# A change to a kernel

A Trainium2 kernel in Tile. Each change is traced through the code before it is run; then its result is given, and at the end why.

## The inputs

From the reference program:

~~~python
D_MODEL = 1024
BATCH = 1
SEQ = 512
DEPTH = 2
N_MIXERS = 2
N_RWKV_LAYERS = (DEPTH + 1) // 2
N_DSA_LAYERS = DEPTH // 2
N_META = 16
D_FF = 2816
NORM_EPS = 1e-6
HEAD_DIM = 64
ROPE_DIM = HEAD_DIM // 4
ROPE_THETA = 500000.0
RWKV_HEADS = D_MODEL // HEAD_DIM
D_DECAY_LORA = 64
D_AAA_LORA = 64
D_GATE_LORA = 160
RWKV_LN_EPS = 64e-5
ATT_HEADS = D_MODEL // HEAD_DIM
ATT_KV_HEADS = 4
ATT_GROUP = ATT_HEADS // ATT_KV_HEADS
IDX_HEADS = 8
IDX_DIM = 64
TOPK_MAX = 256
Q_BLOCK = 128
ATT_Q_W = ATT_HEADS * HEAD_DIM
ATT_KV_W = ATT_KV_HEADS * HEAD_DIM
IDX_Q_W = IDX_HEADS * IDX_DIM
ATT_SPLITS = (ATT_Q_W, ATT_Q_W + ATT_KV_W, ATT_Q_W + 2 * ATT_KV_W,
              ATT_Q_W + 2 * ATT_KV_W + IDX_Q_W, ATT_Q_W + 2 * ATT_KV_W + IDX_Q_W + IDX_DIM)
ATT_IN_W = ATT_Q_W + 2 * ATT_KV_W + IDX_Q_W + IDX_DIM + IDX_HEADS
kernel_name = "hybrid_rwkv7_dsa_macaron"
_drawn_inputs = setup_inputs
def setup_inputs(seed: int = 0) -> dict:
    key = jax.random.key(seed)
    ks = jax.random.split(key, 32)
    f32 = jnp.float32
    def nrm(k, shape, scale):
        return jax.random.normal(k, shape, f32) * scale
    D = D_MODEL
    A = N_RWKV_LAYERS
    S = N_DSA_LAYERS
    return {
        "x": nrm(ks[0], (BATCH, SEQ, D), 1.0),
        "meta": nrm(ks[1], (N_META, D), 1.0),
        "norm_g": 1.0 + nrm(ks[2], (DEPTH, 3, D), 0.02),
        "ffn_w_in": nrm(ks[3], (DEPTH, 2, D, 2 * D_FF), D ** -0.5),
        "ffn_w_out": nrm(ks[4], (DEPTH, 2, D_FF, D), D_FF ** -0.5),
        "rk_mix": jax.random.uniform(ks[5], (A, 6, D), f32),
        "rk_w_r": nrm(ks[6], (A, D, D), D ** -0.5),
        "rk_w_k": nrm(ks[7], (A, D, D), D ** -0.5),
        "rk_w_v": nrm(ks[8], (A, D, D), D ** -0.5),
        "rk_w_o": nrm(ks[9], (A, D, D), D ** -0.5),
        "rk_w0": -0.6 + nrm(ks[10], (A, D), 0.3),
        "rk_w1": nrm(ks[11], (A, D, D_DECAY_LORA), D ** -0.5),
        "rk_w2": nrm(ks[12], (A, D_DECAY_LORA, D), 0.1 * D_DECAY_LORA ** -0.5),
        "rk_a0": nrm(ks[13], (A, D), 0.1),
        "rk_a1": nrm(ks[14], (A, D, D_AAA_LORA), D ** -0.5),
        "rk_a2": nrm(ks[15], (A, D_AAA_LORA, D), 0.1 * D_AAA_LORA ** -0.5),
        "rk_g1": nrm(ks[16], (A, D, D_GATE_LORA), D ** -0.5),
        "rk_g2": nrm(ks[17], (A, D_GATE_LORA, D), D_GATE_LORA ** -0.5),
        "rk_k_k": 0.85 + nrm(ks[18], (A, D), 0.05),
        "rk_k_a": 1.0 + nrm(ks[19], (A, D), 0.05),
        "rk_r_k": nrm(ks[20], (A, RWKV_HEADS, HEAD_DIM), 0.1),
        "rk_lnx_g": 1.0 + nrm(ks[21], (A, D), 0.02),
        "rk_lnx_b": nrm(ks[22], (A, D), 0.02),
        "at_w_in": nrm(ks[23], (S, D, ATT_IN_W), D ** -0.5),
        "at_q_g": 1.0 + nrm(ks[24], (S, HEAD_DIM), 0.02),
        "at_k_g": 1.0 + nrm(ks[25], (S, HEAD_DIM), 0.02),
        "at_w_o": nrm(ks[26], (S, ATT_Q_W, D), ATT_Q_W ** -0.5),
    }
def setup_inputs(seed=0):
    import zlib
    import numpy as np
    out = dict(_drawn_inputs(seed))
    spreads = {}
    factors = {'rk_w1': 5.015,
     'rk_w2': 4.946,
     'rk_k_k': 5.362,
     'rk_lnx_g': 3.678,
     'rk_lnx_b': 3.611,
     'at_q_g': 8.0,
     'at_k_g': 8.0}
    for name, (base, spread) in spreads.items():
        noise = np.random.default_rng([zlib.crc32(name.encode()), seed]).standard_normal(out[name].shape)
        drawn = base * np.exp(spread * noise) if base else spread * noise
        out[name] = __import__('jax').numpy.asarray(drawn.astype(out[name].dtype))
    for name, factor in factors.items():
        out[name] = (out[name] * factor).astype(out[name].dtype)
    return out
~~~

## The kernel

This version passes the check below. Parts that the changes do not touch are left out, as marked.

~~~python
import math
from contextlib import ExitStack, contextmanager
import numpy as np
import concourse.bass as bass
import concourse.tile as tile
from concourse import mybir
from concourse._compat import with_exitstack
F32 = mybir.dt.float32
F32R = mybir.dt.float32r
I32 = mybir.dt.int32
AF = mybir.ActivationFunctionType
OP = mybir.AluOpType
AX = mybir.AxisListType
D = 1024
DT = 8
# ... lines 16 to 27 left out
CH = 32
# ... lines 29 to 31 left out
NG, MIX, W0, A0, KK, KA, RK, LNG, LNB = 0, 48, 96, 104, 112, 120, 128, 136, 144
# ... lines 33 to 43 left out
def ffn_blocks(l, j, groups=(0, 4), part=None):
    win, wout = f"win{l}{j}", f"wout{l}{j}"
    out = []
    for g in range(*groups):
        f0, f1 = GROUPS[g]
        tiles = []
# ... lines 50 to 61 left out
def proj_steps():
# ... lines 63 to 72 left out
    for step in rest + [("g1", d) for d in range(DT)]:
# ... lines 74 to 78 left out
def proj_blocks():
    out = []
    for kind, *a in proj_steps():
# ... lines 82 to 87 left out
        elif kind == "g1":
            out += [blk("g1", a[0], m) for m in range(2)]
# ... lines 90 to 109 left out
def plan(stages=STAGES):
# ... lines 111 to 129 left out
    for p, k in zip(outs, ("keep", "again")):
# ... lines 131 to 133 left out
    assert all(units[5 + i] == units[ffns[2] + i] for i in AGAIN)
    order, early = [], 0
    for u, unit in enumerate(units):
# ... lines 137 to 142 left out
def unit_width(u):
    (_, _, c0, c1), at = u[-1]
    return at + c1 - c0
def pack(units, mats):
    wall, c = np.empty(128 * sum(unit_width(u) for u in units), np.float32), 0
    for u in units:
        w = unit_width(u)
        t = wall[c:c + 128 * w].reshape(128, w)
        for (key, k, c0, c1), at in u:
            t[:, at:at + c1 - c0] = mats[key][k * 128:(k + 1) * 128, c0:c1]
        c += 128 * w
    return wall
class Weights:
    def __init__(self, nc, pool, dram, wall, plan, raw_bufs, bufs, ahead):
# ... lines 157 to 159 left out
        self.raw_bufs, self.bufs, self.ahead = raw_bufs, bufs, ahead
        self.flat = [(i, p) for i, unit in enumerate(self.units) if self.kind[i] != "save" for p in unit]
# ... lines 162 to 165 left out
    def load(self):
# ... lines 167 to 169 left out
        r = self.pool.tile([128, 1024], F32, name="wraw", bufs=self.raw_bufs)
        c0 = int(self.start[u])
        self.nc.sync.dma_start(r[:, :n], self.wall[c0:c0 + 128 * n].rearrange("(p n) -> p n", n=n))
        self.raw[u] = r[:, :n]
    def round(self, last):
        n = len(self.units)
        while self.nhi <= min(last, n - 1):
            while self.nraw < min(self.nlo + self.raw_bufs, n):
# ... lines 178 to 183 left out
    def split(self, last):
        while self.nlo <= min(last, len(self.units) - 1):
# ... lines 186 to 210 left out
        u, (p, at) = self.flat[self.pos]
# ... lines 212 to 220 left out
class Clock:
# ... lines 222 to 227 left out
        self.slot, self.seen, self.free, self.count, self.bufs = {}, {}, {}, {}, {}
    def tile(self, ap, bufs):
        x = ap.tensor
        k = self.count[x.tag] = self.count.get(x.tag, -1) + 1
        self.slot[x.name] = (x.tag, k % bufs)
        self.bufs[x.tag] = bufs
# ... lines 234 to 238 left out
    def when(self, engine, ap, write):
        name = ap.tensor.name
        slot = self.slot.get(name, name)
# ... lines 242 to 246 left out
        p0, p1, c0, c1 = self.span(ap)
        t = self.free.get(slot, 0.0)
        for e in list_:
# ... lines 250 to 253 left out
            if (write or e[1]) and end > t and e[2] < p1 and p0 < e[3] and e[4] < c1 and c0 < e[5]:
                t = end
        return t, list_, (write, p0, p1, c0, c1, engine)
# ... lines 257 to 264 left out
    def add(self, engine, key, args, kw):
        aps = [a for a in (*args, *kw.values()) if hasattr(a, "tensor")]
        outs = [a for k, a in kw.items() if k in ("out", "accum_out")]
        outs += [] if "out" in kw else aps[:1]
        at = [self.when(engine, a, any(a is o for o in outs)) for a in aps]
        t = self.t
        start = max([t[engine]] + [x[0] for x in at])
        sizes = [int(np.prod(a.shape[1:])) for a in aps]
        if key == "dma_start":
            t[engine] = start + self.DMA_ISSUE
            t["dma"] = max(t["dma"], start) + 4 * sizes[0] * aps[0].shape[0] * self.DMA_BYTE
            end = max(t["dma"], start) + self.DMA
            at = [(x, l, (*p[:5], "dma")) for x, l, p in at]
        else:
            fixed, each = self.PRICE[engine]
            n = max(sizes)
            if engine == "tensor":
                n = max(sizes[0], aps[1].shape[-1])
                if aps[1].dtype == F32:
                    quarter = key == "matmul" and aps[1].shape[0] <= 64 and aps[1].shape[-1] <= 64
                    n *= 3 if quarter else 4 if key == "matmul" else 2
            table = next((a for a in args if a in (AF.Silu, AF.Exp, AF.Sigmoid)), None) if engine == "scalar" else None
            if table and table != self.table:
                self.table = table
                start += 1300
            end = t[engine] = start + fixed + n * each
            end += self.SIGNAL
            if self.chain and engine != "tensor":
                self.chain.ready = max(self.chain.ready, end)
        for _, list_, place in at:
            list_.append((end, *place))
            if len(list_) > 60:
                del list_[:30]
class Timed:
    def __init__(self, engine, name, clock):
        self.engine, self.name, self.clock = engine, name, clock
    def __getattr__(self, key):
        f = getattr(self.engine, key)
        def call(*args, **kw):
            r = f(*args, **kw)
            self.clock.add(self.name, key, args, kw)
# ... lines 306 to 313 left out
        self.pool, self.bufs, self.clock = pool, bufs, clock
    def tile(self, *args, **kw):
        t = self.pool.tile(*args, **kw)
        self.clock.tile(t, kw.get("bufs", self.bufs))
        return t
# ... lines 319 to 321 left out
class Lag:
# ... lines 323 to 334 left out
    def flush(self):
        while self.queue:
            self.tick()
class Split:
    def __init__(self, pool, n, r, name, bufs=1):
# ... lines 340 to 360 left out
        self.pairs, self.t0, self.tiles = pairs, r[0], {}
# ... lines 362 to 382 left out
CST = (("ident", 128), ("bd", 128), ("mask", 64), ("reset", 297), ("hsel", 2), ("causal", 128), ("cos", 80),
       ("sin", 80))
def constants():
    c = {"ident": np.eye(128), "bd": np.kron(np.eye(2), np.ones((64, 64)))}
    s, t = np.arange(CH)[:, None], np.arange(CH)[None, :]
# ... lines 388 to 398 left out
def trunk(ctx, tc, wall, plan, h0, vec, cstd, gqk, out, stop=None, gap=0.0, share=400.0, slack=200.0, fulls={}):
# ... lines 400 to 402 left out
    def tile_pool(name, bufs=1, **kw):
        with tc.tile_pool(name=name, bufs=bufs, **(kw if "space" in kw else dict(reuse_waits="tile", **kw))) as pool:
            yield Pool(pool, bufs, clock)
    consts = ctx.enter_context(tile_pool("consts"))
    wpool = ctx.enter_context(tile_pool("wpool"))
    work = ctx.enter_context(tile_pool("work", 2))
# ... lines 409 to 425 left out
    def load_constants(pool, *keys):
        c0 = 0
        for k, w in CST:
            if k in keys:
                cst[k] = pool.tile([128, w], F32, name=k)
                nc.gpsimd.dma_start(cst[k], cstd[:, c0:c0 + w])
            c0 += w
    load_constants(consts, "ident")
    ident = cst["ident"]
    nc.vector.tensor_scalar(vecs[:, QG:QG + 1], vecs[:, QG:QG + 1], -0.125, None, op0=OP.mult)
    nc.vector.tensor_scalar(vecs[:, OKA:OKA + 8], vecs[:, KA:KA + 8], -1.0, 1.0, op0=OP.mult, op1=OP.add)
# ... lines 437 to 442 left out
    def col(c):
        return vecs[:, c:c + 1]
    def bank():
        return psum.tile([128, 512], F32, name="acc", bufs=4)
    def bbank(tag="bg"):
        return psum.tile([128, 512], F32, name=tag, bufs={"bg": 3, "ry": 1}[tag])
# ... lines 449 to 455 left out
    def newton(y, x, it, a):
        nc.vector.tensor_scalar(it, x.bitcast(I32), 1, None, op0=OP.logical_shift_right)
        nc.vector.tensor_scalar(y.bitcast(I32), it, -1.0, 1597463007.0, op0=OP.mult, op1=OP.add)
        for _ in range(3):
            nc.vector.tensor_mul(a, x, y)
            nc.vector.scalar_tensor_tensor(a, a, -0.5, y, op0=OP.mult, op1=OP.mult)
            nc.vector.scalar_tensor_tensor(y, a, 1.5, y, op0=OP.add, op1=OP.mult)
            yield -500
    class Norm:
        def __init__(self, i, tag="bg"):
            self.gcol, self.tag = NG + 8 * i, tag
            self.ss, self.last, self.rstd = {}, {}, {}
        def add(self, d, r, lag=None):
            n = r[1] - r[0]
            hs = h[:, d, r[0]:r[1]]
            def square():
                if d == 0 or d == DT - 1:
                    t = work.tile([128, 272], F32, name="last" if d else "ss", bufs=2)
                    (self.last if d else self.ss)[r] = t
                else:
                    t = work.tile([128, 272], F32, name="tb", bufs=4)
                nc.scalar.activation(t[:, :n], hs, AF.Square)
                if 0 < d < DT - 1:
                    add = lambda: nc.vector.tensor_add(self.ss[r][:, :n], self.ss[r][:, :n], t[:, :n])
                    lag.later(1, add) if lag else add()
            lag.later(1, square) if lag else square()
        def stat(self, r, keep=True, hold=False):
# ... lines 483 to 488 left out
            for i, src in enumerate((self.ss[r], self.last[r])):
# ... lines 490 to 492 left out
            st = work.tile([128, 3, 4], F32, name="nst", bufs=1)
            it = work.tile([128, 4], I32, name="nsti", bufs=1)
            x, y, a = (st[:q, j, :nq] for j in range(3))
            nc.vector.tensor_scalar(x, p[:q, :nq], EPS, None, op0=OP.add)
            for _ in newton(y, x, it[:q, :nq], a):
                pass
            def spread():
# ... lines 500 to 504 left out
                if keep:
                    self.rstd[r] = work.tile([128, 272], F32, name="rstd", bufs=2)
# ... lines 507 to 511 left out
        def apply(self, d, r, dst):
            n = r[1] - r[0]
            nc.vector.scalar_tensor_tensor(dst, h[:, d, r[0]:r[1]], col(self.gcol + d), self.rstd[r][:, :n],
                                           op0=OP.mult, op1=OP.mult)
        def steps(self, X, r):
            n = r[1] - r[0]
            ts = {}
            for d in range(DT + 1):
                if d < DT:
                    ts[d] = work.tile([128, 288], F32, name="tb", bufs=4)
                    self.apply(d, r, ts[d][:, :n])
                if d:
                    split(*X.at(d - 1, r), ts[d - 1][:, :n])
# ... lines 525 to 527 left out
        def gain(self, d, X, r):
            hi, lo = X.at(d, r)
            hs, g = h[:, d, r[0]:r[1]], col(self.gcol + d)
            nc.scalar.activation(hi, hs, AF.Copy, scale=g)
            nc.vector.scalar_tensor_tensor(lo, hs, g, hi.bitcast(F32), op0=OP.mult, op1=OP.subtract)
# ... lines 533 to 536 left out
    def residual(m, r, p, c):
        s = slice(*r)
        nc.vector.scalar_tensor_tensor(h[:, m, s], p, c, h[:, m, s], op0=OP.mult, op1=OP.add)
    def ffn(l, j, r, X, HID, nxt=None, done=None, groups=(0, 4), norm=None, xdone=None, tanh=False,
# ... lines 541 to 544 left out
        def gate_up(pg, pu, f):
            g = work.tile([128, 288], F32, name="ta")
            t = work.tile([128, 288], F32, name="tb", bufs=4)
# ... lines 548 to 554 left out
            elif tanh:
                def double():
                    nc.vector.scalar_tensor_tensor(g[:, :n], g[:, :n], 1.0, pg[:, :n], op0=OP.add, op1=OP.mult)
                    nc.vector.tensor_mul(t[:, :n], g[:, :n], pu[:, :n])
                nc.scalar.activation(g[:, :n], pg[:, :n], AF.Tanh, scale=0.5)
# ... lines 560 to 565 left out
        def finish(m, p, last):
            residual(m, r, p[:, :n], 0.25 if tanh else 0.5)
            if last and nxt:
                nxt.add(m, r, lag)
            if last and done:
                done(m, r)
        for g in range(*groups):
            f0, f1 = GROUPS[g]
            fs = list(range(f0, f1))
            if part == "first":
                for f in range(2):
                    ps = [bank(), bank()] if f == 0 else [bbank(), bbank("ry")]
                    for p, m in zip(ps, (f, FT + f)):
# ... lines 579 to 594 left out
            elif g == 0:
                tiles = [m for f in (0, 1) for m in (f, FT + f)]
                ps = [bank() for _ in tiles]
                for d in range(DT):
                    for m, p in zip(tiles, ps):
# ... lines 600 to 602 left out
                    if norm:
                        norm.add(d, r)
# ... lines 605 to 633 left out
            for i, (f, m) in enumerate(first_tiles(f0, f1)):
# ... lines 635 to 645 left out
            for m in range(3, DT):
                p = bank()
                for f in range(f0, f1):
# ... lines 649 to 653 left out
                    if f == f0 + 1:
                        next(steps, None)
# ... lines 656 to 658 left out
    def beside(*gens):
        chains.extend(Chain(g) for g in gens)
        return chains[-len(gens)]
    def step(c):
        clock.chain = c
        x = next(c.gen, "end")
# ... lines 665 to 672 left out
    def run(main, name=""):
        full = fulls.get(name, FULL.get(name, 3000.0))
        for need in main:
            stuck = []
            while need:
# ... lines 678 to 684 left out
            while clock.t["tensor"] < end and max(clock.t["vector"], clock.t["scalar"]) < clock.t["tensor"] + full:
                c = next((c for c in chains if c not in stuck and c.ready + gap <= clock.t["tensor"]), None)
# ... lines 687 to 690 left out
    def drain():
        stuck = []
        while chains:
# ... lines 694 to 696 left out
    def early(main, norm, r, at=12, X=None, start=0, every=4, apart=0):
# ... lines 698 to 705 left out
        for i, c in enumerate(main):
# ... lines 707 to 711 left out
            if X and i >= start and i > at and not spread and (own.ready - 800 <= clock.t["tensor"] or i >= due):
                steps = steps or norm.steps(X(), r)
                mine(next, steps, None)
# ... lines 715 to 722 left out
    class Range:
        def __init__(self, r):
            self.r = r
            self.pad = 16 if r == A else 0
            self.n = r[1] - r[0] + self.pad
            self.nch = self.n // CH
            self.have = set()
            self.parts = [(0, 8, 32), (8, 9, 16)] if self.pad else [(0, 8, 32)]
            self.L, self.T = {}, {}
        def spread(self, dst, p, f, **kw):
            nc.scalar.activation(dst[:, :8], chunks(p[:, :256]), f, **kw)
            if self.pad:
                nc.scalar.activation(dst[:, 8, :self.pad], p[:, 256:], f, **kw)
    hnlast = consts.tile([128, DT, 1], F32, name="hnlast")
    def chunks(ap):
        return ap.rearrange("p (c t) -> p c t", t=CH)
    def proj(R, norm, pairs, core, ahead, park=None):
        r, pad, nch = R.r, R.pad, R.nch
        n = R.n - pad
        hn2 = [core.tile([128, 4, 1 + 288], F32, name="ynat", bufs=2) for _ in range(2)]
        hn = [hn2[d // 4][:, d % 4] for d in range(DT)]
        for i in range(2):
            if pad:
# ... lines 746 to 750 left out
        xx = [core.tile([128, 4, 288], F32, name="bu", bufs=2) for _ in range(2)]
        xm, slot, late = {}, {}, []
        def mix(i, d):
            x = work.tile([128, 288], F32, name="tb", bufs=4)
            nc.vector.scalar_tensor_tensor(x[:, :n], xx[d // 4][:, d % 4, :n], col(MIX + 8 * i + d),
                                           hn[d][:, 1:1 + n], op0=OP.mult, op1=OP.add)
# ... lines 757 to 763 left out
            while late and not queue:
# ... lines 765 to 773 left out
        def mixes(k):
            while k and queue and pairs.free:
# ... lines 776 to 780 left out
                if (i, d) == (5, 3) and park:
                    park.move(nc, core.tile([128, 2, 2, 256], F32R, name="bu", bufs=2))
                if i == 2 and pad and d % 4 == 3:
                    nc.scalar.activation(hnlast[:, d - 3:d + 1], hn2[d // 4][:, :, n:n + 1], AF.Copy)
                k -= 1
        def need(i, d):
            while (i, d) not in xm:
# ... lines 788 to 792 left out
        R.BKV = core.tile([128, DT, 9, 3, CH], F32, name="BKV")
        pa_ = core.tile([128, 2, DT, 297], F32, name="gm")
        R.P = pa_[:, 0].rearrange("p m (c t) -> p m c t", t=33)
        R.a = pa_[:, 1]
        R.sg = core.tile([128, 2, 288], F32, name="sg")
# ... lines 798 to 802 left out
        if pad:
            for t in (R.BKV[:, :, 8, 1:3, pad:], R.P[:, :, 8, 1 + pad:], R.a[:, :, n:288]):
# ... lines 805 to 808 left out
        def evac(key, m, p):
            if (key, m) == ("wr", 0):
                assert (5, 3) not in queue
                R.AR = core.tile([128, DT, 9, 2, CH], F32, name="AR")
                if pad:
                    nc.gpsimd.memset(R.AR[:, :, 8, 1, pad:], 0.0)
            dst = R.AR[:, m, :nch, 1] if key == "wr" else R.BKV[:, m, :nch, 1 if key == "wk" else 2]
            R.spread(dst, p, AF.Copy)
            R.have.add((key, m))
        def lora_end(key, p):
            x, src = (xw if key == "lw" else xa), p[:, :n]
            if key == "lw":
                t = work.tile([128, 288], F32, name="ta")
# ... lines 822 to 825 left out
        def decay(m):
            pw, pa = bbank(), bbank()
            for p, key, x in ((pw, "w2", xw), (pa, "a2", xa)):
                for i, w in enumerate(W.take(blk(key, 0, m))):
                    nc.tensor.matmul(p[:, :n], w, x, start=i == 0, stop=i == 1)
            y = R.P[:, m].rearrange("p c t -> p (c t)")[:, :33 * nch]
            R.spread(R.P[:, m, :nch, 1:33], pw[:, :n], AF.Sigmoid, bias=col(W0 + m))
            nc.scalar.activation(R.a[:, m, :n], pa[:, :n], AF.Sigmoid, bias=col(A0 + m))
            nc.vector.tensor_tensor_scan(y, cst["reset"][:, :33 * nch], y, 0.0, op0=OP.mult, op1=OP.add)
        def powers(kind, i):
            ms = slice(4 * i, 4 * i + 4)
            if kind == "E":
                for m in range(4 * i, 4 * i + 4):
                    nc.scalar.activation(R.BKV[:, m, :nch, 0], R.P[:, m, :nch, 1:33], AF.Exp, bias=up, scale=EHALF)
            else:
                nc.scalar.activation(R.P[:, ms, :nch], R.P[:, ms, :nch], AF.Sigmoid, bias=down, scale=-EHALF)
                R.have |= {("P", m) for m in range(4 * i, 4 * i + 4)}
        mixof = {"wk": 2, "lw": 1, "la": 4, "wv": 3, "wr": 0}
        ps, pl, pg = {}, None, None
        for kind, *st in proj_steps():
            if kind == "d":
# ... lines 847 to 851 left out
                for m, p in enumerate(ps, 4 * g):
# ... lines 853 to 858 left out
                if g:
                    done(mixof[key], *ds)
                    mixes(len(ds))
                    if not queue and pairs.free:
                        next(ahead)
                yield
            elif kind == "lora":
                key, d = st
                if d == 0:
                    pl = key, bbank("ry" if key == "lw" else "bg")
# ... lines 869 to 881 left out
            else:
# ... lines 883 to 885 left out
                for m in range(2):
                    mm3(pg[m][:, :n], W.take(blk("g1", d, m)), x, d == 0, d == DT - 1)
# ... lines 888 to 891 left out
                if pairs.free:
                    next(ahead, None)
                yield
        R.have.add("all")
    def prep(R, core):
        n, nch = R.n, R.nch
        q = 96 if R.pad else 128
        nq = n // q
        expand = core.tile([128, 1024], F32R, name="prod")
        e16 = (ident[:, c:c + 16].unsqueeze(2).to_broadcast([128, 16, 64]) for c in (0, 32))
        nc.vector.tensor_tensor(expand.rearrange("p (h e) -> p h e", e=64), *e16, op=OP.add)
        def pieces(m, p):
            k3 = R.BKV[:, m, :nch, 1]
            b3 = R.BKV[:, m, :nch, 0]
            a = R.a[:, m, :n]
            kk = work.tile([128, 288], F32, name="pa", bufs=1)[:, :n]
            t = work.tile([128, 288], F32, name="pb", bufs=1)[:, :n]
            kc, tk = chunks(kk), chunks(t)
            P = R.P[:, m, :nch, 1:33]
            nc.scalar.activation(t, a, AF.Identity, bias=col(OKA + m), scale=col(KA + m))
            nc.vector.scalar_tensor_tensor(kc, k3, col(KK + m), chunks(p[:, :n]), op0=OP.mult, op1=OP.mult)
            nc.vector.scalar_tensor_tensor(R.AR[:, m, :nch, 0], kc, -1.0, R.P[:, m, :nch, 0:32],
                                           op0=OP.mult, op1=OP.mult)
            nc.gpsimd.tensor_tensor(kk, kk, a, op=OP.mult)
            z = work.tile([128, 288], F32, name="pz", bufs=1)[:, :n]
            nc.vector.tensor_mul(chunks(z), P, b3)
            yield -500
            nc.vector.tensor_mul(tk, tk, k3)
            nc.vector.scalar_tensor_tensor(b3, chunks(z), 2.0, b3, op0=OP.subtract, op1=OP.mult)
            nc.scalar.activation(R.PC[:, :8, m, 0], R.P[:, m, :8, 32], AF.Copy, scale=math.exp(UP))
            if R.pad:
                nc.scalar.activation(R.PC[:, 8:9, m, 0], R.P[:, m, 8:9, 32 - R.pad], AF.Copy, scale=math.exp(UP))
            nc.vector.scalar_tensor_tensor(k3, tk, -1.0, b3, op0=OP.mult, op1=OP.mult)
            nc.vector.scalar_tensor_tensor(b3, kc, -1.0, b3, op0=OP.mult, op1=OP.mult)
            yield -500
        def squares(m):
            t = work.tile([128, 288], F32, name="pa" if m % 2 else "pb", bufs=1)[:, :n]
            nc.scalar.activation(chunks(t), R.BKV[:, m, :nch, 1], AF.Square, scale=col(KK + m))
# ... lines 930 to 940 left out
        ss = work.tile([128, 3, 16], F32, name="kss", bufs=1)[:q, :nq]
        rn = work.tile([128, 3, 16], F32, name="krn", bufs=1)[:q, :nq]
        nc.vector.tensor_scalar(ss, pv[:q], 1e-24, None, op0=OP.max)
        it = work.tile([128, 3, 16], I32, name="kri", bufs=1)[:q, :nq]
        a2 = work.tile([128, 3, 16], F32, name="kra", bufs=1)[:q, :nq]
# ... lines 946 to 950 left out
        rt = core.tile([128, 288], F32R, name="rs")
# ... lines 952 to 955 left out
        for m in range(DT + 1):
            if m < DT:
                while ("P", m) not in R.have:
# ... lines 959 to 964 left out
        for m in range(DT):
            while ("wr", m) not in R.have:
                yield None
            r3 = R.AR[:, m, :nch, 1]
# ... lines 969 to 971 left out
    def lmat(R, core):
        R.G = core.tile([128, 9, DT, 64], F32, name="gm")
        for c in range(R.nch):
            yield "bg", R.BKV[:, :, c], R.AR[:, :, c]
            p = bbank()
            pv = p.rearrange("p (m t) -> p m t", t=64)
            for m in range(DT):
                for s in (slice(0, 64), slice(64, 128)):
                    nc.tensor.matmul(pv[s, m], R.BKV[s, m, c, 0:2], R.AR[s, m, c], start=True, stop=True)
            nc.vector.tensor_mul(R.G[:, c], pv, mask[:, None, :].to_broadcast([128, DT, 64]))
            i, (c0, c1, _) = next(x for x in enumerate(R.parts) if c < x[1][1])
            if c == c0:
                R.L[i], R.T[i] = (dram.tile([2, c1 - c0, 8, CH, CH], F32, name=f"{n}{c1 - c0}") for n in "LT")
                done = c0
            if c == c1 - 1 or c % 2 == 0:
                for par in range(2):
                    nc.gpsimd.dma_start(R.L[i][par, done - c0:c + 1 - c0].rearrange("c q s t -> s (c q) t"),
# ... lines 989 to 991 left out
            if c == c1 - 1:
                R.have.add(("L", i))
    def inverse(R, core):
        def load(i):
            c0, c1, nt = R.parts[i]
            k = 16 * (c1 - c0)
            if nt == CH:
                L = core.tile([128, CH, CH], F32, name="ynat", bufs=2)
            else:
                L = work.tile([128, 288], F32, name="pz", bufs=1)[:, :nt * nt].rearrange("p (s t) -> p s t", t=nt)
            nc.gpsimd.dma_start(L[:k], R.L[i].rearrange("p c q s t -> (p c q) s t")[:, :nt, :nt])
            return L
        def there(i):
            yield 5000
            R.have.add(("T", i))
        nxt = None
        for i, (c0, c1, nt) in enumerate(R.parts):
            while ("L", i) not in R.have:
                yield None
            L = nxt or load(i)
            k = 16 * (c1 - c0)
            pr = core.tile([128, 1024], F32, name="prod")
            if nt == CH:
                TT = core.tile([128, CH, CH], F32, name="ynat", bufs=2)
            else:
                TT = pr[:, 512:512 + nt * nt].rearrange("p (s t) -> p s t", t=nt)
            nc.gpsimd.memset(TT[:k], 0.0)
            nc.gpsimd.memset(TT[:k].rearrange("p s t -> p (s t)")[:, 0:nt * nt:nt + 1], 1.0)
            yield 5000
            ns = 0
            for t in range(nt - 1):
                a, b = t + 1, nt - 1 - t
                pv = pr[:k, :a * b].rearrange("p (a b) -> p a b", b=b)
                dst = TT[:k, 0:t + 1, t + 1:nt]
                nc.vector.tensor_tensor(pv, TT[:k, 0:t + 1, t:t + 1].to_broadcast([k, a, b]),
                                        L[:k, t:t + 1, t + 1:nt].to_broadcast([k, a, b]), op=OP.mult)
                nc.vector.tensor_add(dst, dst, pv)
                ns += 150 + 2.1 * a * b
                if ns > 500:
                    yield -500
                    ns = 0
            nxt = load(i + 1) if ("L", i + 1) in R.have else None
            nc.gpsimd.dma_start(R.T[i].rearrange("p c q s t -> (p c q) s t")[:, :nt, :nt], TT[:k])
            for n0, n1 in ((c0, c0 + 1), (c0 + 1, c1)):
                for par in range(2):
                    if n0 < n1:
                        nc.gpsimd.dma_start(R.G[64 * par:64 * par + nt, n0:n1, :, 0:nt]
                                          .rearrange("s c q t -> s (c q) t"),
                                          R.T[i][par, n0 - c0:n1 - c0, :, :nt, :nt].rearrange("c q s t -> s (c q) t"))
            beside(there(i))
        R.have.add("inverse")
    def scan(R, core, S):
        def tiles():
            bu = core.tile([128, 2, DT, 64], F32, name="bu", bufs=2)
            return bu[:, 0], bu[:, 1]
        def transposes(c, half, bkn, uv):
            ms = slice(4 * half, 4 * half + 4)
            yield "bg", R.BKV[:, ms, c]
            p = bbank()
            pv = p.rearrange("p (m j) -> p m j", j=128)
            for m in range(4):
                nc.tensor.transpose(pv[0:96, m], R.BKV[:, 4 * half + m, c], ident)
            nc.scalar.activation(bkn[0:64, ms], pv[0:64, :, 0:64], AF.Copy)
# ... lines 1055 to 1060 stand in the diff
        ynat = None
        for c in range(R.nch):
            bkn, uv = nxt
            more = c + 1 < R.nch
            while ("T", next(i for i, x in enumerate(R.parts) if c < x[1])) not in R.have:
                yield None
            yield "ry", S, R.G[:, c], uv
            ry = bbank("ry")
            rv = ry.rearrange("p (m i) -> p m i", i=64)
            for m in range(DT):
                for o in (0, 64):
                    nc.tensor.matmul(rv[o:o + 64, m], R.AR[o:o + 64, m, c], S[o:o + 64, m],
                                     start=m == 0, stop=False, skip_group_check=True)
            for m in range(DT):
                for o in (0, 64):
                    nc.tensor.matmul(rv[o:o + 32, m], R.G[o + 32:o + 64, c, m, 0:32], uv[o + 32:o + 64, m],
                                     start=False, stop=True, skip_group_check=True)
            rs = core.tile([128, DT, 64], F32, name="rs")
            nc.scalar.activation(rs[0:32], rv[0:32], AF.Copy)
            nc.vector.tensor_copy(rs[64:96], rv[64:96])
# ... lines 1081 to 1090 stand in the diff
            for m in range(DT):
                for o in (0, 64):
                    nc.tensor.matmul(u3[o:o + 32, m], R.G[o:o + 32, c, m, 0:32], rs[o:o + 32, m],
                                     start=True, stop=True)
            nc.scalar.activation(uv[0:32], u3[0:32], AF.Copy)
            nc.vector.tensor_copy(uv[64:96], u3[64:96])
            if more:
                yield from transposes(c + 1, 1, *nxt)
            yield ry, uv
            def state():
                sp_ = bbank()
                s3 = sp_.rearrange("p (m i) -> p m i", i=64)
                for m in range(DT):
                    for o in (0, 64):
                        nc.tensor.matmul(s3[o:o + 64, m], bkn[o:o + 64, m], uv[o:o + 64, m], start=True, stop=True)
                nc.vector.tensor_add(S, S, s3)
                nc.vector.tensor_mul(S, S, R.PC[:, c].to_broadcast([128, DT, 64]))
            if more:
                yield "bg", bkn, uv
                state()
            for m in range(DT):
                for o in (0, 64):
                    nc.tensor.matmul(rv[o:o + 64, m], R.G[o:o + 64, c, m], uv[o:o + 64, m],
                                     start=False, stop=True, skip_group_check=True)
# ... lines 1115 to 1157 stand in the diff
        mu, va, rs, tt = (st[:n, i] for i in range(4))
        b3 = lambda ap: ap.unsqueeze(2).to_broadcast([n, 16, 64])
        nc.vector.tensor_reduce(mu, y[:n], axis=AX.X, op=OP.add)
        nc.vector.tensor_scalar(mu, mu, 1.0 / 64, None, op0=OP.mult)
        nc.vector.tensor_sub(y[:n], y[:n], b3(mu))
        nc.scalar.activation(sq[:n], y[:n], AF.Square)
        yield 0
        nc.vector.tensor_reduce(va, sq[:n], axis=AX.X, op=OP.add)
        nc.vector.tensor_scalar(va, va, 1.0 / 64, 64e-5, op0=OP.mult, op1=OP.add)
        for _ in newton(rs, va, it[:n], tt):
# ... lines 1168 to 1174 stand in the diff
            yield "bg", y[:n]
            p = bbank()
            pq = p.rearrange("p (m t) -> p m t", t=128)
            for m in range(m0, m0 + 4):
                nc.tensor.transpose(pq[:, m - m0, :n], y[:n].rearrange("p (m o) i -> p m (o i)", o=2)[:, m],
                                    ident[:n, :n])
            for m in range(m0, m0 + 4):
# ... lines 1182 to 1187 stand in the diff
                yield None
            R.PC = core.tile([128, 9, DT, 1], F32, name="PC")
            yield from prep(R, core)
            while "all" not in R.have:
                yield None
            yield from lmat(R, core)
        def second():
            while ("L", 0) not in R.have:
                yield None
            yield from scan(R, core, S)
        beside(second(), first(), inverse(R, core))
    def gates(R):
        n = R.n - R.pad
        R.gates = [pairs.take() for _ in range(2)]
        shi, slo = (t for _, t in R.gates)
        nc.gpsimd.memset(shi[64:128, 1].bitcast(F32), 0.0)
        nc.gpsimd.memset(slo[:, 1].bitcast(F32), 0.0)
        yield
        nc.scalar.activation(shi[:, 0, :n], R.sg[:, 0, :n], AF.Copy)
        yield
        nc.vector.tensor_sub(slo[:, 0, :n], R.sg[:, 0, :n], shi[:, 0, :n].bitcast(F32))
        nc.scalar.activation(shi[:64, 1, :n], R.sg[:64, 1, :n], AF.Copy)
        yield
        nc.scalar.activation(slo[:32, 1, :n], R.sg[:32, 1, :n], AF.Copy)
        e = shi[32:64, 1, :n]
        nc.vector.tensor_sub(e, R.sg[32:64, 1, :n], e.bitcast(F32))
    def outproj(R, pairs, nxt, last=None):
        r = R.r
        n = R.n - R.pad
        shi, slo = (t for _, t in R.gates)
        xs, slot = {}, {}
        def gate(m):
            p = bbank()
            mm3(p[:, :n], W.take(blk("g2", 0, m)), (shi[:, 0, :n], slo[:, 0, :n]), True, False)
            w = W.take(blk("g2", 1, m))
            nc.tensor.matmul(p[:, :n], w[0], shi[:, 1, :n], start=False, stop=False)
            nc.tensor.matmul(p[:, :n], w[1], slo[:, 1, :n], start=False, stop=True)
            t = work.tile([128, 288], F32, name="tb", bufs=4)
            y = R.AR[:, m, :, 1]
            nc.vector.scalar_tensor_tensor(chunks(t[:, :256]), y[:, :8], col(LNB + m), chunks(p[:, :256]),
                                           op0=OP.add, op1=OP.mult)
            if R.pad:
                nc.vector.scalar_tensor_tensor(t[:, 256:n], y[:, 8, :R.pad], col(LNB + m), p[:, 256:n],
                                               op0=OP.add, op1=OP.mult)
            slot[m] = pairs.take()
            xs[m] = [slot[m][1][:, j, :n] for j in range(2)]
            split(*xs[m], t[:, :n])
        def end(m, p):
            residual(m, r, p[:, :n], 1.0)
            nxt.add(m, r)
        for m in range(3):
            gate(m)
            yield
        ps = [bank() for _ in range(3)]
# ... lines 1242 to 1262 left out
    norms = [Norm(i, "ry" if i == 2 else "bg") for i in range(6)]
    def first(main):
        for i, c in enumerate(main):
            if i % 4 == 0 and 4 <= i // 4 < 4 + DT:
                norms[0].add(i // 4 - 4, B)
# ... lines 1268 to 1286 left out
        run(early(first(main), norm, B, at=64, X=lambda: other, start=180, every=30) if other else main, name)
# ... lines 1288 to 1291 left out
    def joined():
        main = proj(RB, norms[1], pairs, core, stepsA)
        for i, c in enumerate(early(outproj(RA, pairs, norms[2]), norms[1], B, at=9, apart=4)):
            if i in (27, 31, 35):
                assert B in norms[1].rstd
                next(main)
            yield c
        yield from early(main, norms[2], A, at=100, apart=16)
    mid, right = ExitStack(), ExitStack()
    pairs = Pairs(right.enter_context(tile_pool("pairs", side="right")), 14)
    core = mid.enter_context(tile_pool("core"))
    load_constants(core, "bd", "mask", "reset", "hsel")
    bd, mask = cst["bd"], cst["mask"]
    S = core.tile([128, DT, 64], F32, name="S")
    nc.gpsimd.memset(S, 0.0)
    RA, RB = Range(A), Range(B)
    spare = core.tile([128, DT + 1, 2, 256], F32R, name="AR")
    XP = Whole(spare)
    ffn_stage(0, 0, A, norms[1], "f00a", other=XP)
    core_work(RA, core, S)
# ... lines 1312 to 1314 left out
    def prefix(main):
        left, spread = [], None
        for i, _ in enumerate(ffn(0, 0, B, XP, HB, done=left, part="first")):
# ... lines 1318 to 1321 left out
            elif i in (17, 20, 23, 26):
                next(main)
        gate, lag = left
        for i, c in enumerate(main):
# ... lines 1326 to 1333 left out
    run(prefix(proj(RA, norms[1], pairs, core, stepsB, HB)), "pA")
    ffn_stage(0, 0, B, norms[1], "f00b", XB, stepsB, xdone=gates(RA), HID=HB, part="rest")
    drain()
    core_work(RB, core, S)
# ... lines 1338 to 1346 left out
    def first_x(main):
        steps = None
        for i, c in enumerate(main):
            if i == 12:
                steps = norms[3].steps(XS["xa"], A)
            if i >= 15 and i % 4 == 3 and A in norms[3].rstd:
                next(steps, None)
# ... lines 1354 to 1360 left out
    at = ctx.enter_context(tile_pool("at"))
# ... lines 1362 to 1370 left out
    run(early(ffn(0, 1, B, XS["xb"], HB, norms[3], groups=(0, 2)), norms[4], A, X=x_of(A, "xa"), start=40))
# ... lines 1372 to 1376 left out
    gb = work.tile([128, 288], F32, name="pa", bufs=1)[:, :128].rearrange("p (a b) -> p a b", b=64)
    nc.gpsimd.dma_start(gb, gqk.rearrange("(o a) b -> o a b", o=1).broadcast_to([128, 2, 64]))
    turns = {}
    for q in ("cos", "sin"):
        turns[2, q] = cst[q].rearrange("p (i e) -> p i e", e=16)
        for w in range(2):
            turns[w, q] = at.tile([128, 5, 16], F32, name=f"{q}{w}")
            nc.vector.tensor_tensor(turns[w, q], turns[2, q], gb[:, w:w + 1, 0:16].to_broadcast([128, 5, 16]),
                                    op=OP.mult)
# ... lines 1386 to 1392 left out
    have = set()
    def upper_lo(k, p, c=None):
# ... lines 1395 to 1397 left out
        else:
            nc.vector.scalar_tensor_tensor(k, p, c[64:128], k.bitcast(F32), op0=OP.mult, op1=OP.subtract)
    def stacked(name, bufs, x, c=None):
# ... lines 1401 to 1403 left out
        yield "bg", xd
# ... lines 1405 to 1412 left out
        else:
            nc.scalar.activation(q[:, 0], pv, AF.Identity, scale=c)
            nc.vector.scalar_tensor_tensor(q[:, 1], pv, c, q[:, 0].bitcast(F32), op0=OP.mult, op1=OP.subtract)
        return q
    def rope(x, nh, k, i, which):
# ... lines 1418 to 1420 left out
        t = work.tile([128, 288], F32, name="pa", bufs=1)
        tv = t.rearrange("p (q h a e) -> p q h a e", q=2, a=2, e=8)
        tc_, ts = (tv[:k, q, :nh] for q in range(2))
        nc.vector.tensor_tensor(tc_, xv, cs_, op=OP.mult)
        nc.vector.tensor_tensor(ts, xv, sn, op=OP.mult)
        nc.vector.tensor_sub(xv[:, :, 0], tc_[:, :, 0], ts[:, :, 1])
        nc.vector.tensor_add(xv[:, :, 1], tc_[:, :, 1], ts[:, :, 0])
    def idx(X, QI, toks):
        for g in range(2):
# ... lines 1430 to 1442 left out
            for i in tl:
# ... lines 1444 to 1447 left out
                else:
                    nc.scalar.activation(QI[i][:, 292:576], ps[i][:, 0:284], AF.Copy)
                    nc.scalar.activation(wi[:, i - 1], ps[i][:, 284:292], AF.Copy, scale=8 ** -0.5 * 64 ** -0.5)
    def idx_heads(i, QI):
# ... lines 1452 to 1456 left out
        yield "bg", q[:k]
# ... lines 1458 to 1468 left out
    def select(i):
        Wd = 144 + 128 * i
        sc = at.tile([128, T], F32, name="sc", bufs=1)
        for hh in range(8):
            if hh % 4 == 0:
                q = yield from stacked("qis", 1, qi[i][:, 64 * hh:64 * hh + 256])
            for s0, s1 in segments(Wd):
                s = slice(s0, s1)
                yield "bg", q, kiT[:, s]
# ... lines 1478 to 1481 left out
                if hh == 0:
                    nc.vector.tensor_scalar(sc[:, s], p, wi[:, i, 0:1], None, op0=OP.mult)
                else:
                    nc.vector.scalar_tensor_tensor(sc[:, s], p, wi[:, i, hh:hh + 1], sc[:, s],
                                                   op0=OP.mult, op1=OP.add)
# ... lines 1487 to 1495 left out
        nc.vector.tensor_scalar(b[:, :Wd], wk[:, :Wd], -1.5 * BIG, BIG, op0=OP.is_gt, op1=OP.mult)
        nc.vector.scalar_tensor_tensor(b[:, Wd - 128:Wd], cst["causal"], -1.0, b[:, Wd - 128:Wd],
                                       op0=OP.mult, op1=OP.max)
        bias[i] = b
    def heads(g, xs):
# ... lines 1501 to 1508 left out
        for j, (i, x) in enumerate(xs.items()):
# ... lines 1510 to 1512 left out
            nc.vector.tensor_reduce(ss[:k, j * nh:j * nh + nh], v3(sq[:k, :64 * nh]), axis=AX.X, op=OP.add)
            yield -500
        nc.vector.tensor_scalar(ss, ss, 1.0 / 64, EPS, op0=OP.mult, op1=OP.add)
        yield from newton(rs, ss, it[:, :nt * nh], tt)
        yield -1000
        for j, (i, x) in enumerate(xs.items()):
            k = TOK[i][1] - TOK[i][0]
            xv = v3(x[:k, :64 * nh])
            nc.vector.tensor_tensor(xv, xv, rs[:k, j * nh:j * nh + nh].unsqueeze(2).to_broadcast([k, nh, 64]),
                                    op=OP.mult)
            rope(x[:, :64 * nh], nh, k, i, which)
            if g:
                qx[i, g - 1] = x
                if g == 2:
                    have.add(("q", i))
                yield -500
            else:
                kd = at.tile([128, 4, 2, 64], F32, name="kd", bufs=1)
                nc.vector.tensor_copy(kd[:k], xv[:, :, None, :].to_broadcast([k, 4, 2, 64]))
                yield "bg", kd[:k]
# ... lines 1533 to 1537 left out
                nc.scalar.activation(kt, pv[:, :, :k], AF.Identity, scale=col(QG + 1))
                upper_lo(kt, pv[:, :, :k], col(QG + 1))
# ... lines 1540 to 1562 left out
    def attend(i, XO):
# ... lines 1564 to 1568 left out
        def logits(c):
            g = c // 2
            while (i, g) not in qs:
# ... lines 1572 to 1578 left out
            for j, (s0, s1) in enumerate(sg):
                yield "bg", q, kT[:, g, s0:s1]
# ... lines 1581 to 1585 left out
                for o in (0, 1):
                    nc.vector.tensor_tensor_reduce(out=pr[2 * c + o][:, s0:s1], in0=ps[o], in1=b[:, s0:s1],
                                                   scale=1.0, scalar=3e38, op0=OP.add, op1=OP.min,
                                                   accum_out=mn[o][:, j:j + 1])
            for o in (0, 1):
# ... lines 1591 to 1593 left out
                nc.scalar.activation(lg[:, :Wd], lg[:, :Wd], AF.Exp, bias=mn[o][:, 0:1], scale=-1.0,
                                     accum_out=sm[:, 2 * c + o:2 * c + o + 1])
        def divide(c):
            r = sm[:, 2 * c:2 * c + 2]
            nc.vector.reciprocal(r, r)
            for o in (0, 1):
                x = pr[2 * c + o][:, :Wd]
                nc.vector.tensor_scalar(x, x, r[:, o:o + 1], None, op0=OP.mult)
        def turn(hh):
# ... lines 1603 to 1605 left out
            for k0 in range(0, nb, 4):
                ks = range(k0, min(k0 + 4, nb))
                yield "bg", pr[hh][:, :Wd]
# ... lines 1609 to 1614 left out
        def values(g):
            q, c0 = g // 2, 256 * (g % 2)
            yield "ry" if g % 2 == 0 else po[q][:, c0:c0 + 256], pt[g]
            if g % 2 == 0:
                po[q] = bbank("ry")
            for kb in range(nb):
                for o in (0, 1):
                    nc.tensor.matmul(po[q][64 * o:64 * o + 64, c0:c0 + 256], V[:, kb, 64 * g:64 * g + 64],
# ... lines 1623 to 1630 left out
        for c in range(9):
# ... lines 1632 to 1635 left out
            if c < 8 and c % 2:
                have.add(("logits", i, c // 2))
# ... lines 1638 to 1643 left out
    def ao(XO, r, nxt, X=None):
        for m in range(DT):
# ... lines 1646 to 1652 left out
            else:
                nxt.add(m, r)
# ... lines 1655 to 1662 left out
    def turn_q(i):
        groups = [(j, g) for j in (i, i + 1) for g in range(4)]
        for k, (j, g) in enumerate(groups):
            while ("q", j) not in have or (k > 1 and ("logits", *groups[k - 2]) not in have):
                yield None
            qs[j, g] = yield from stacked("qs", 2, qx[j, g // 2][:, 256 * (g % 2):256 * (g % 2) + 256], col(QG))
    def attend_range(q, i, name):
        while ("q", i + 1) not in have or i - 1 not in bias:
# ... lines 1671 to 1673 left out
        while i not in bias:
# ... lines 1675 to 1677 left out
    def heads_chain():
        for _ in range(3):
            while not hs:
# ... lines 1681 to 1683 left out
    def tiles_of(toks):
        t = at.tile([128, 5, 4, 128], F32, name="pt", bufs=1).rearrange("p a b c -> p (a b c)")
        return {i: t[:, 640 * j:640 * j + 640] for j, i in enumerate(toks)}
    QI = tiles_of((1, 2, 0))
    run(idx(XS["xa"], QI, (0, 1, 2)))
    beside(chain(*(idx_heads(i, QI) for i in (0, 1, 2)), select(0), select(1)))
    run(ffn(0, 1, B, XS["xb"], HB, norms[3], groups=(2, 4)))
    beside(heads_chain(), attend_range(QA, 1, "xa"), turn_q(1))
    run(early(kvq(XS["xa"], (0, 1, 2)), norms[3], B, X=x_of(B, "xb"), every=2), "kvqA")
    have.add(QA)
# ... lines 1694 to 1698 left out
    beside(heads_chain(), chain(idx_heads(3, QI), idx_heads(4, QI), select(2), select(3)))
    beside(attend_range(QB, 3, "xb"), turn_q(3))
    run(early(kvq(XS["xb"], (3, 4)), norms[5], QA, X=x_of(QA, "xa"), every=2), "kvqB")
    have.add(QB)
# ... lines 1703 to 1707 left out
def lay_out(i):
# ... lines 1709 to 1713 left out
    def pad(a, rows, width, c0=0):
        z = np.zeros((rows, width), np.float32)
        z[:a.shape[0], c0:c0 + a.shape[1]] = a
# ... lines 1717 to 1728 left out
    mats["g1"] = pad(np.concatenate([a, a[:, 128:]], 1), D, 256)
    mats["g2"] = pad(np.concatenate([b, b[128:]], 0), 256, D)
# ... lines 1731 to 1754 left out
~~~

## The check

Each version is built for the chip and then run in the instruction-level simulator with its race detector on. The run must end, and the outputs must be finite and agree with the reference within bounds. A version can fail by a data race, a semaphore race, a deadlock, NaN or inf, wrong values, a read of memory that it has not written, or a refusal by the build. The simulator fills memory that was never written with NaN and refuses most reads of bytes that still belong to an earlier tile. Tile gives a tile its slot at its first write; tiles of one tag take their slots in the order in which the code first writes them, while other ready work may be reordered; a deadlock over slots is found when the kernel is built.

## Change 1, to the kernel above

~~~diff
--- before.py
+++ after.py
@@ -1055,6 +1055,7 @@
             nc.scalar.activation(bkn[64:128, ms], pv[0:64, :, 64:128], AF.Copy)
             nc.scalar.activation(uv[32:64, ms], pv[64:96, :, 0:64], AF.Copy)
             nc.scalar.activation(uv[96:128, ms], pv[64:96, :, 64:128], AF.Copy)
+        groups = ((0, 1), (1, 5), (5, 9)) if R.pad else ((0, 4), (4, 8))
         nxt = tiles()
         for half in range(2):
             yield from transposes(0, half, *nxt)
@@ -1081,10 +1082,8 @@
             if more:
                 nxt = tiles()
                 yield from transposes(c + 1, 0, *nxt)
-            if c % 4 == 3 or not more:
-                while "inverse" not in R.have:
-                    yield None
-                beside(bonus(R, c - c % 4, c % 4 + 1))
+            if c % 2 or not more:
+                beside(bonus(R, c - c % 2, c % 2 + 1))
             yield "bg", rs
             u = bbank()
             u3 = u.rearrange("p (m i) -> p m i", i=64)
@@ -1115,43 +1114,46 @@
             if not more and R.r == A:
                 yield "bg", bkn, uv
                 state()
-            q = c % 4
+            g0, g1 = next(x for x in groups if c < x[1])
+            q = c - g0
             if q == 0:
                 ynat = core.tile([128, 16, 64], F32, name="ynat", bufs=2)
             yv = ynat.rearrange("p (m o) i -> p m o i", o=2)
             for o in (0, 64):
                 nc.scalar.activation(yv[32 * q:32 * q + 32, :, o // 64], rv[o + 32:o + 64], AF.Copy)
             yield 0
-            if q == 3 or not more:
-                posts = post(R, core, ynat, c - q, q + 1)
+            if c == g1 - 1:
+                posts = post(R, core, ynat, g0, g1 - g0)
                 if more:
                     beside(posts)
                 else:
                     yield from posts
     def bonus(R, c0, k):
         n = CH * k
-        def rk(m):
-            both = work.tile([128, 288], F32, name="pb" if m % 4 else "pa", bufs=1)
-            ts = both[:, :128], both[:, 128:256]
-            for j, t in enumerate(ts):
-                nc.gpsimd.tensor_tensor(chunks(t[:, :n]), R.AR[:, m + j, c0:c0 + k, 1],
-                                        R.BKV[:, m + j, c0:c0 + k, 1], op=OP.mult)
-                nc.scalar.activation(t[:, :n], t[:, :n], AF.Identity, scale=col(RK + m + j))
-            return ts
-        t = rk(0)
-        for m in range(0, DT, 2):
-            yield "bg", t[0][:, :n], t[1][:, :n]
+        def grid(ap):
+            return ap[:, :4 * n].rearrange("p (m c t) -> p m c t", m=4, t=CH)
+        def rk(m0, name):
+            t = work.tile([128, 288], F32, name=name, bufs=1)
+            nc.gpsimd.tensor_tensor(grid(t), R.AR[:, m0:m0 + 4, c0:c0 + k, 1], R.BKV[:, m0:m0 + 4, c0:c0 + k, 1],
+                                    op=OP.mult)
+            for j in range(4):
+                s = t[:, j * n:(j + 1) * n]
+                nc.scalar.activation(s, s, AF.Identity, scale=col(RK + m0 + j))
+            return t[:, :4 * n]
+        while c0 and ("bonus", c0 - 1) not in R.have:
+            yield None
+        ts = rk(0, "pa"), rk(4, "pb")
+        for m0, t in zip((0, 4), ts):
+            yield "bg", t
             p = bbank()
-            for j in range(2):
-                nc.tensor.matmul(p[:, j * 128:j * 128 + n], bd, t[j][:, :n], start=True, stop=True)
-            if m + 2 < DT:
-                t = rk(m + 2)
-            for j in range(2):
-                nc.vector.tensor_tensor(R.AR[:, m + j, c0:c0 + k, 1], chunks(p[:, j * 128:j * 128 + n]),
-                                        R.BKV[:, m + j, c0:c0 + k, 2], op=OP.mult)
-        R.have.add(("bonus", c0))
+            nc.tensor.matmul(p[:, :4 * n], bd, t, start=True, stop=True)
+            nc.vector.tensor_tensor(R.AR[:, m0:m0 + 4, c0:c0 + k, 1], grid(p),
+                                    R.BKV[:, m0:m0 + 4, c0:c0 + k, 2], op=OP.mult)
+        R.have |= {("bonus", c) for c in range(c0, c0 + k)}
     def post(R, core, y, c0, k):
         n = CH * k
+        while "inverse" not in R.have or c0 and ("post", c0 - 1) not in R.have:
+            yield None
         st = work.tile([128, 4, 16], F32, name="st", bufs=1)
         it = work.tile([128, 16], I32, name="sti", bufs=1)
         sq = core.tile([128, 16, 64], F32, name="prod")
@@ -1168,7 +1170,7 @@
             pass
         yield 0
         nc.vector.tensor_mul(y[:n], y[:n], b3(rs))
-        while ("bonus", c0) not in R.have:
+        while not all(("bonus", c) in R.have for c in range(c0, c0 + k)):
             yield None
         yield 0
         for m0 in range(0, DT, 4):
@@ -1182,6 +1184,7 @@
                 z = R.AR[:, m, c0:c0 + k, 1]
                 nc.vector.scalar_tensor_tensor(z, chunks(pq[:, m - m0, :n]), col(LNG + m), z,
                                                op0=OP.mult, op1=OP.add)
+        R.have.add(("post", c0 + k - 1))
     def core_work(R, core, S):
         def first():
             while ("wk", DT - 1) not in R.have:
~~~

### Trace

1. The diff, hunk by hunk.
- Hunk 1 adds `groups`: (0,1),(1,5),(5,9) for range A, (0,4),(4,8) for B. It touches no memory.
- Hunk 2 starts `bonus` on pairs of chunks and removes the wait on "inverse". It touches `R.AR[..., 1]` and the tags "pa", "pb", "bg".
- Hunk 3 takes `q` and the allocation of `ynat` (tag "ynat", bufs=2) from `groups`, and calls `post(g0, g1 - g0)`.
- Hunk 3 also rewrites `bonus`: four m per tile, one `matmul` of width `4 * n`, a wait on the previous bonus, one flag per chunk.
- Hunk 3 also adds to `post` a wait on "inverse" and on the previous post (tags "st", "sti", "prod").
- Hunk 4 makes `post` wait for every chunk's bonus flag.
- Hunk 5 sets `("post", c0 + k - 1)`.

2. Bonus indices. For A, `nch` = 9. c=1 gives (0,2), c=3 gives (2,2), c=5 gives (4,2), c=7 gives (6,2), and c=8 with `not more` gives (8,1). For B the last call is c=7, (6,2). Every chunk is covered once. The wait `("bonus", c0 - 1)` asks for 1, 3, 5, 7, and the previous call sets each of these.

3. Bonus shapes. With k=2, n=64 and `4 * n` = 256, within the tile's 288 columns and the bank's 512. With k=1 the width is 128. `grid` orders columns m, c, t, so `t[:, j * n:(j + 1) * n]` is m0+j and matches `col(RK + m0 + j)`. `R.AR[:, m0:m0 + 4, c0:c0 + k, 1]` is [128,4,k,32], as is `grid(t)`. The GpSimd multiply has only SBUF operands and writes all `4 * n` columns before the activation and the `matmul` read them. The VectorE multiply has one PSUM input, `grid(p)`; the Trainium skill, "PSUM — Partial Sum Buffer", allows a VectorE instruction at most one tensor input from PSUM. One `start=True` matmul fills the bank region read afterwards.

4. Does bonus overwrite r before the scan reads it? The scan reads `R.AR[o:o + 64, m, c]` in the first `rv` matmuls of trip c, and `beside(bonus(...))` stands after them in the same trip. Chunk c-1 was read one trip earlier. `lmat` read these chunks before ("L", 0) was set, which covers chunks 0 to 7; chunk 8's bonus follows ("T", 1), hence ("L", 1). Each write is traced after its readers.

5. Are "pa" and "pb" free without the wait on "inverse"? `prep` uses them, and `first()` finishes `prep` before `lmat`, which the scan waits for. `inverse` takes "pz", "prod" and "ynat" only. The bonuses follow each other through the flag, so each single slot passes from tile to tile in trace order.

6. Group indices in A. c=0: q=0, rows 0:32, `post(0,1)`. c=1: q=0, new `ynat`. c=4: q=3, rows 96:128, `post(1,4)`. c=8: q=3, `post(5,4)` inline. `post` reads `y[:n]` with n=32 or 128, all written. It waits for bonus flags 0; 1 to 4; 5 to 8, all of which get set. The pad positions of chunk 8 were processed by `post` with k=1 before; they now share a tile, and the statistics are per row.

7. The removed wait: can `ynat` exceed two slots? Users of the tag in A, in trace order: `hn2[0]`, `hn2[1]`, L0, TT0, then the scan's Y0 (c=0), Y1 (c=1), Y2 (c=5). For part 1, nt=16, so `L` is in "pz" and `TT` lies in `pr` ("prod"); neither takes "ynat". L0's last reader is the inversion loop, TT0's is `dma_start(R.T[i]...)`. Both are traced before `there(0)` sets ("T", 0), which the scan needs at c=0. Y0 and Y1 therefore find slots whose readers are already traced.

8. Y2 at c=5 needs the slot of Y0, whose readers are in `post(0,1)`. That post waits for "inverse" and for ("bonus", 0). Previously the scan itself stalled at c=3 until "inverse"; now nothing printed stalls it before c=8. Can the scan write Y2 while `post(0,1)` is still untraced? "inverse" needs ("L", 1), one more `lmat` chunk after ("L", 0), then a 15-trip loop with nt=16. The cost sum over t of 150 + 2.1·a·b is 15·150 + 2.1·680, about 3700 ns, after a `yield 5000`. ("T", 0) itself comes after a `yield 5000` in `there(0)`, started at the moment part 1 begins. So "inverse" is set roughly 4 µs of model time after the scan starts. A scan trip holds about 80 matmuls, 8 transposes and several dependent copies, so five trips last far longer. `post(0,1)` is then free from about c=1, when bonus (0,2) starts. The chain scheduler (`step`, `run`, `drain`) is partly left out, so this rests on model timing.

9. If the order were reversed, the ScalarE copy into Y2 would stand before `post`'s `Square` of Y0 in trace order. The scan's later trips need nothing from `post`. `post(0,1)` needs "bg" banks, which are shared with the scan and first written in code order; `ry` (bufs=1) of c=6 needs c=5's `rv` read by that copy. A "bg" tile of c=6 traced before `post`'s bank would close a cycle. The reversed order needs `post(0,1)` delayed past the write at c=5, against the estimate of step 8.

10. "prod" in `post`. `sq` is allocated after the new wait on "inverse", so it follows `pr` of part 1 and all its readers in trace order. The wait on `("post", c0 - 1)` asks for 0 and 4 in A and 3 in B, set as `c0 + k - 1`. It keeps "st", "sti" and "prod" to one post at a time.

11. Range B. `parts` has one entry, and "inverse" is set right after `beside(there(0))`, before ("T", 0). Y0 (c=0) and Y1 (c=4) use two slots. B's `hn2` takes "ynat" in `joined`, after the `drain()` that finishes A's posts.

12. Post writes `z = R.AR[:, m, c0:c0 + k, 1]` after the bonus flags. `post(0,1)` touches chunk 0 only and `post(1,4)` chunks 1 to 4; bonus (4,2) has finished by then and bonus (6,2) touches other chunks. Tile tracks the dependencies and emits all semaphores, and none is written by hand. No tile grows.

13. Weighing. No certain fault appears in indices, shapes, operands or reads. The one possible fault is a slot deadlock at the first write of Y2 at c=5, should `post(0,1)` be traced too late. The riskiest new access is that write; it is covered by "inverse" arriving early in the scan, and the move of `while "inverse" not in R.have` into `post` protects "prod". The forecast is a pass, with deadlock at build the remaining risk.

Verdict before the run: it passes the check (chance of passing: 80 in 100).

### Result

The version passed the check. It also gave the right result on a Trainium2 chip.

## Why change 1 passed

A near version deadlocked:

~~~text
DeadlockException: Deadlock detected!
Tile pa_12999 (needed by I-13000, InstTensorTensor from kernel.py::304) is waiting for a slot of tag 'pa' (without tag= or offset=, a tile's tag is its name) of pool 'work' (bufs=1); all of that tag's slots are held by pa_12987.
Tile wraw_13127 (needed by I-13128, InstDMACopy from kernel.py::304) is waiting for a slot of tag 'wraw' (without tag= or offset=, a tile's tag is its name) of pool 'wpool' (bufs=4); all of that tag's slots are held by wraw_12753, wraw_12909, wraw_12940, wraw_13036.
If the tiles on a line above must be live at the same time, raise bufs= for their tag or give some of them another tag.
[cut]
~~~

From that version to this one:

~~~diff
--- before.py
+++ after.py
@@ -1141,4 +1141,6 @@
                 nc.scalar.activation(s, s, AF.Identity, scale=col(RK + m0 + j))
             return t[:, :4 * n]
+        while c0 and ("bonus", c0 - 1) not in R.have:
+            yield None
         ts = rk(0, "pa"), rk(4, "pb")
         for m0, t in zip((0, 4), ts):
@@ -1151,5 +1153,5 @@
     def post(R, core, y, c0, k):
         n = CH * k
-        while "inverse" not in R.have:
+        while "inverse" not in R.have or c0 and ("post", c0 - 1) not in R.have:
             yield None
         st = work.tile([128, 4, 16], F32, name="st", bufs=1)
@@ -1183,4 +1185,5 @@
                 nc.vector.scalar_tensor_tensor(z, chunks(pq[:, m - m0, :n]), col(LNG + m), z,
                                                op0=OP.mult, op1=OP.add)
+        R.have.add(("post", c0 + k - 1))
     def core_work(R, core, S):
         def first():
~~~

The weakest place is `bonus`, which now takes both single-slot tiles at once, `ts = rk(0, "pa"), rk(4, "pb")`, and then yields at `yield "bg", t` before the `matmul` that reads them. The scan starts a new `bonus` every two chunks with `beside(...)`, so two chains can be open together.

The rule comes from the code and the message: tag "pa" has `bufs=1`, so a new "pa" tile gets the slot only after the previous tile's last reader. The line `while c0 and ("bonus", c0 - 1) not in R.have` holds each bonus until the previous one has traced its last instruction, so every earlier reader and its "bg" bank stand before the next first write.

Without that line the near version deadlocked: `pa_12999`, needed by the InstTensorTensor I-13000, waits for the slot held by `pa_12987`. I-13000 is likely the GpSimd multiply in `rk` of a later bonus, traced before the `matmul` that would free `pa_12987`; the printed message does not show the rest of the cycle. The `wraw` line is likely a consequence of the stall.

The passing kernel also used "pa" in `bonus`, but started it once per four chunks and after the wait on "inverse". The wait on `("post", c0 - 1)` serialises "st", "sti" and "prod" likewise; a version lacking only that wait is not run.

The trace in hindsight. Step 5 decided it: the bonus flag passes the single slots "pa" and "pb" on in trace order, which is the wait the near version lacked. The sum in step 8 recounts as 2250 + 1428 = 3678 ns. Steps 8 and 9 rested on the partly left-out `step`, `run` and `drain` and on an estimate of model time. The result settles that doubt for this build: no deadlock over "ynat" arose at c=5. Step 13 ranked that write as the riskiest, while the near version's message names "pa".

To carry over. When a change starts a side chain more often and that chain holds `bufs=1` tiles across a `yield`, check that a wait keeps the next instance from allocating the same tag until the previous instance's last reader has been traced.
